# A change to a kernel

A Trainium2 kernel in Tile. Each change is traced through the code before it is run; then its result is given, and at the end why.

## The inputs

From the reference program:

~~~python
D_MODEL = 1024
BATCH = 1
SEQ = 1024
DEPTH = 2
DEC_BATCH = 8
DEC_SEQ = 4
PAST_LEN = 1024
PAGE_SIZE = 128
N_A_LAYERS = DEPTH // 2
N_B_LAYERS = DEPTH - N_A_LAYERS
GLA_HEADS = 4
GLA_QK = D_MODEL // 2
GLA_V = D_MODEL
GLA_DK = GLA_QK // GLA_HEADS
GLA_DV = GLA_V // GLA_HEADS
GLA_LR = 16
GLA_TAU = 16.0
GLA_CHUNK = 64
GLA_IN = 2 * GLA_QK + 2 * GLA_V + GLA_LR
HEAD_DIM = 128
N_KV = 4
Q_PER_KV = 2
N_QH_GROUP = N_KV * Q_PER_KV
DIL_GROUPS = ((128, 1), (512, 4), (2048, 16))
N_GROUPS = len(DIL_GROUPS)
MAX_WINDOW = max(w for w, _ in DIL_GROUPS)
ROPE_DIM = HEAD_DIM // 4
ROPE_THETA = 500000.0
FFN_HIDDEN = ((8 * D_MODEL + 3 * 256 - 1) // (3 * 256)) * 256
PLE_DIM = 256
EPS = 1e-6
NEG_INF = -1e30
kernel_name = 'yoco_gla_dilated_swa_decode_step'
_drawn_inputs = setup_inputs
def setup_inputs(seed: int = 0) -> dict:
    key = jax.random.key(seed)
    keys = iter(jax.random.split(key, 32))
    def nrm(shape, scale):
        return jax.random.normal(next(keys), shape, jnp.float32) * scale
    def gain(shape):
        return 1.0 + nrm(shape, 0.02)
    buf = min(MAX_WINDOW, PAST_LEN)
    return {
        'x_prompt': nrm((BATCH, SEQ, D_MODEL), 1.0),
        'x_sample': nrm((DEC_BATCH, DEC_SEQ, D_MODEL), 1.0),
        'p_prompt': nrm((DEPTH, BATCH, SEQ, PLE_DIM), 1.0),
        'p_sample': nrm((DEPTH, DEC_BATCH, DEC_SEQ, PLE_DIM), 1.0),
        'state_gla': nrm((N_A_LAYERS, DEC_BATCH, GLA_HEADS, GLA_DK, GLA_DV), 0.5),
        'cache_k': nrm((DEC_BATCH, buf, N_KV, HEAD_DIM), 1.0),
        'cache_v': nrm((DEC_BATCH, buf, N_KV, HEAD_DIM), 1.0),
        'a_norm': gain((N_A_LAYERS, D_MODEL)),
        'a_w_in': nrm((N_A_LAYERS, D_MODEL, GLA_IN), D_MODEL ** -0.5),
        'a_w_gk_up': nrm((N_A_LAYERS, GLA_LR, GLA_QK), GLA_LR ** -0.5),
        'a_b_gk': nrm((N_A_LAYERS, GLA_QK), 0.1),
        'a_onorm': gain((N_A_LAYERS, GLA_DV)),
        'a_w_o': nrm((N_A_LAYERS, GLA_V, D_MODEL), GLA_V ** -0.5),
        'kv_norm': gain((D_MODEL,)),
        'w_kv': nrm((D_MODEL, 2 * N_KV * HEAD_DIM), D_MODEL ** -0.5),
        'k_norm': gain((HEAD_DIM,)),
        'b_norm': gain((N_B_LAYERS, D_MODEL)),
        'b_w_q': nrm((N_B_LAYERS, D_MODEL, N_GROUPS * N_QH_GROUP * HEAD_DIM), D_MODEL ** -0.5),
        'b_q_norm': gain((N_B_LAYERS, HEAD_DIM)),
        'b_w_o': nrm((N_B_LAYERS, N_QH_GROUP * HEAD_DIM, D_MODEL), (N_QH_GROUP * HEAD_DIM) ** -0.5),
        'f_norm': gain((DEPTH, D_MODEL)),
        'f_w_in': nrm((DEPTH, D_MODEL, 2 * FFN_HIDDEN), D_MODEL ** -0.5),
        'f_w_out': nrm((DEPTH, FFN_HIDDEN, D_MODEL), FFN_HIDDEN ** -0.5),
        'e_norm': gain((DEPTH, D_MODEL)),
        'e_w_proj': nrm((DEPTH, PLE_DIM, D_MODEL), PLE_DIM ** -0.5),
        'e_w_gate': nrm((DEPTH, D_MODEL, D_MODEL), D_MODEL ** -0.5),
    }
def setup_inputs(seed=0):
    import zlib
    import numpy as np
    out = dict(_drawn_inputs(seed))
    spreads = {}
    factors = {'a_onorm': 5.166,
     'kv_norm': 2.72,
     'k_norm': 2.813,
     'b_norm': 8.0,
     'b_q_norm': 8.0,
     'f_norm': 3.468,
     'e_norm': 8.0}
    for name, (base, spread) in spreads.items():
        noise = np.random.default_rng([zlib.crc32(name.encode()), seed]).standard_normal(out[name].shape)
        drawn = base * np.exp(spread * noise) if base else spread * noise
        out[name] = __import__('jax').numpy.asarray(drawn.astype(out[name].dtype))
    for name, factor in factors.items():
        out[name] = (out[name] * factor).astype(out[name].dtype)
    return out
~~~

## The kernel

This version passes the check below. Parts that the changes do not touch are left out, as marked.

~~~python
from contextlib import ExitStack
import concourse.bass as bass
import concourse.tile as tile
from concourse import mybir
from concourse._compat import with_exitstack
from concourse.masks import make_identity
F32 = mybir.dt.float32
F32R = mybir.dt.float32r
BF16 = mybir.dt.bfloat16
I32 = mybir.dt.int32
AF = mybir.ActivationFunctionType
ALU = mybir.AluOpType
AX = mybir.AxisListType
PSUM = bass.MemoryType.PSUM
DRAM = bass.MemoryType.DRAM
NP, NS = 1024, 32
T = NP + NS
CW = T // 3
D = 1024
KT = D // 128
NH = 22
EPS = 1e-6
SC = 128 ** -0.5
FCH = [4, 4, 4, 4, 3, 3]
HT = T // 2
HC = HT // 2
AFTER = 2
EP_AT = (3, 5, 6)
QB = 4
@with_exitstack
def yoco_step_kernel(
    ctx: ExitStack, tc: tile.TileContext,
    x_t, p_t, gains, gk_up_w, w_a, w_lr, w_oa, w_kv, w_q, w_ob, w_fi, w_fo, w_ep, w_eg, s0_in, ck, cv,
# ... lines 34 to 36 left out
):
    nc = tc.nc
    const = ctx.enter_context(tc.tile_pool(name="const", bufs=1))
    wp = ctx.enter_context(tc.tile_pool(name="wp", bufs=2))
    xh_stack = ExitStack()
    raw_stack, mma_stack, mmb_stack, mq_stack = (ExitStack() for _ in range(4))
    def psum(name, stack=ctx, **k):
        return stack.enter_context(tc.tile_pool(name=name, **dict(dict(bufs=1, space=PSUM), **k)))
# ... lines 45 to 47 left out
        def tile(self, *a, **k):
            self.n += 1
            return self.pools[self.n % len(self.pools)].tile(*a, **k)
    sm = Turns(psum("sma"), psum("smb"))
    mm = Turns()
    raws = Turns(ctx.enter_context(tc.tile_pool(name="raw0", bufs=1)))
    def open_products():
        raws.pools.append(raw_stack.enter_context(tc.tile_pool(name="raw1", bufs=1)))
        mm.pools, mm.n = [psum("mma", mma_stack), psum("mmb", mmb_stack, side="right")], 0
    def hand_over():
        mma_stack.close()
        mm.pools.pop(0)
        return psum("mq", mq_stack, bufs=3)
    def close_products():
        raws.pools.pop()
        raw_stack.close()
        mma_stack.close()
        mmb_stack.close()
    dr = ctx.enter_context(tc.tile_pool(name="dr", bufs=1, space=DRAM))
    def v3(t):
        return t[:].rearrange("p (c n) -> p c n", c=3)
    gt = const.tile([128, 64], F32, name="gt")
    nc.scalar.dma_start(gt, gains)
    ones = const.tile([128, 128], F32, name="ones")
    nc.vector.memset(ones, 1.0)
    epsb = const.tile([128, 1], F32, name="epsb")
    nc.vector.memset(epsb, EPS)
    ones_r = const.tile([128, 128], F32R, name="ones_r")
    nc.vector.tensor_copy(ones_r, ones)
# ... lines 77 to 82 stand in the diff
    XH, XL = [], []
    xh_pool = []
    def open_x():
        xh_pool[:] = [xh_stack.enter_context(tc.tile_pool(name="xhl", bufs=16, side="right"))]
    def xtile(name, dtype=F32R):
        return xh_pool[0].tile([128, T], dtype, tag="x", name=name)
    def new_x():
# ... lines 90 to 96 stand in the diff
    Ad = [dr.tile([128, T], F32, name=f"Ad{k}") for k in range(KT)]
    Kd = [dr.tile([128, T], F32, name=f"Kd{k}") for k in range(4)]
    Vd = dr.tile([T, 512], F32, name="Vd")
    def split(hi, lo, x, g=None):
        if g is None:
            nc.scalar.copy(hi, x)
            nc.vector.tensor_tensor(lo, x, hi.bitcast(F32), op=ALU.subtract)
# ... lines 104 to 147 stand in the diff
            xh, xl = x[n]
            for i, (a, b) in enumerate(((hi, xh), (hi, xl), (lo, xh))):
                for c in range(2):
                    nc.tensor.matmul(ps[:, c, :HC], a[:, k, :], b[:, c * HC:(c + 1) * HC],
                                     start=(first and k == 0 and i == 0), stop=(k == len(xs) - 1 and i == 2),
                                     skip_group_check=not first)
    def v2(ap):
        return ap.rearrange("p (c n) -> p c n", c=2)
    def renorm(k, x, g, s=slice(0, T)):
        split(XH[k][:, s], XL[k][:, s], x[:, s], gcol(g + k))
    def like(t, s, ps):
        return t[:, s] if len(ps.shape) == 2 else t[:, s].rearrange("p (c n) -> p c n", c=3)
    def square_sum(ssq, x, first, tmp, bufs=1):
        if first:
            nc.scalar.activation(ssq, x, AF.Square)
        else:
            t = tmp.tile([128, T], F32, tag="sq", name="sq", bufs=bufs)
            nc.scalar.activation(t, x, AF.Square)
            nc.vector.tensor_tensor(ssq, ssq, t, op=ALU.add)
    def norm_done(ssq, n=D):
        for c in range(3):
            s = slice(c * CW, (c + 1) * CW)
            p = sm.tile([128, CW], F32, tag="sm", name="p_n")
# ... lines 171 to 176 stand in the diff
        lo = wp.tile([128, 8, 128], F32R, tag="wlo", name="wlo")
        n = kt * 128
        nc.sync.dma_start(raw[:, :n], src)
        split(*(t[:].rearrange("p k m -> p (k m)")[:, :n] for t in (hi, lo)), raw[:, :n])
        return hi, lo
    def proj(w, xh, xl):
        hi, lo = w
        ps = mm.tile([128, 3, 512], F32, tag="mm", name="mm")
        n = len(xh)
        for k in range(n):
            for i, (a, b) in enumerate(((hi, xh), (hi, xl), (lo, xh))):
                for c in range(3):
                    nc.tensor.matmul(
                        ps[:, c, :CW], a[:, k, :], b[k][:, c * CW:(c + 1) * CW],
                        start=(k == 0 and i == 0), stop=(k == n - 1 and i == 2),
                    )
        return ps[:, :, :CW]
    def pieces(w, xh, xl, last):
        if not last:
            yield slice(0, T), proj(w, xh, xl)
            return
        hi, lo = w
        n = len(xh)
        for c in range(3):
            s = slice(c * CW, (c + 1) * CW)
            ps = mm.tile([128, 3, 512], F32, tag="mm", name="mm")[:, 0, :CW] if c == 0 else sm.tile([128, CW], F32, tag="sm", name="mm")
            for k in range(n):
                for i, (a, b) in enumerate(((hi, xh), (hi, xl), (lo, xh))):
                    nc.tensor.matmul(ps, a[:, k, :], b[k][:, s], start=(k == 0 and i == 0), stop=(k == n - 1 and i == 2))
            yield s, ps
    def scaled(dst, ps, early=False):
        if early:
            nc.scalar.copy(v3(dst), ps)
            nc.vector.tensor_tensor(dst, dst, rstd, op=ALU.mult)
        else:
            nc.vector.tensor_tensor(v3(dst), ps, v3(rstd), op=ALU.mult)
    def rows(dst, src, four=None):
        for g in range(2):
            p = sm.tile([128, 4, 128], F32, tag="sm", name="p_t")
            for i in range(4):
                j = 4 * g + i
                nc.tensor.transpose(p[:, i], src[:, j * 128:(j + 1) * 128], ident)
            nc.scalar.copy(dst[:, 4 * g:4 * g + 4], p)
        p = sm.tile([128, 4, 128], F32, tag="sm", name="p_t")
        n, last = 32, src[:, NP:]
        if four is not None:
            n, last = 128, four
            nc.scalar.copy(last[:].rearrange("p (q t) -> p q t", q=4), src[:, None, NP:].to_broadcast([128, 4, 32]))
        nc.tensor.transpose(p[:n, 0], last, ident)
        nc.scalar.copy(dst[:n, 8], p[:n, 0])
    def load_x():
        first = []
        lr = mm.tile([128, 3, 512], F32, tag="mm", name="mm")
        with tc.tile_pool(name="xi", bufs=1) as xi:
            xs = [xi.tile([128, T], F32, name=f"x{k}") for k in range(KT)]
            ssq = xi.tile([128, T], F32, name="ssq0")
            wl = xi.tile([128, 8, 32], F32, name="wl")
            nc.sync.dma_start(wl[:].rearrange("p k m -> p (k m)"), w_lr)
            wg = xi.tile([128, 8, 32], F32, name="wg")
            nc.vector.tensor_tensor(wg, wl, gt[:, G_A:G_A + 8, None].to_broadcast([128, 8, 32]), op=ALU.mult)
            for k in range(KT):
                nc.sync.dma_start(xs[k], x_t[k])
                for c in range(3):
                    nc.tensor.matmul(lr[32 * c:32 * c + 32, c, :CW], wg[:, k], xs[k][:, c * CW:(c + 1) * CW],
                                     start=(k == 0), stop=(k == 7), tile_position=(0, 32 * c))
                if k < 2:
                    first.append(wtile(w_a[4 * k]))
                if k == 0:
                    new_x()
                renorm(k, xs[k], G_A)
            for k in range(KT):
                square_sum(ssq, xs[k], k == 0, xi, 3)
            norm_done(ssq)
        return lr, first
    def gla(lr, first):
        st = ExitStack()
        stb = ExitStack()
        gc = st.enter_context(tc.tile_pool(name="gc", bufs=1))
        gp = st.enter_context(tc.tile_pool(name="gp", bufs=1))
        gb = stb.enter_context(tc.tile_pool(name="gb", bufs=1, side="right"))
        def et(name):
            return gp.tile([128, T], F32, tag="e", name=name, bufs=4)
# ... lines 259 to 270 left out
        pick = gc.tile([128, 2, 32], F32, name="pick")
# ... lines 272 to 293 left out
                    p = sm.tile([128, CW], F32, tag="sm", name="p_z")
# ... lines 295 to 349 left out
        def head_core(h, hd):
# ... lines 351 to 359 left out
                p = sm.tile([128, 4, 128], F32, tag="sm", name="p_a")
# ... lines 361 to 366 left out
            p = sm.tile([32, 32], F32, tag="sm", name="p_a4")
            nc.tensor.matmul(p, k_in[:, NP:], q_in[:, NP:], start=True, stop=True)
            nc.vector.copy_predicated(att4, causal4, p)
            pq = sm.tile([128, 2, 256], F32, tag="sm", name="p_q")
# ... lines 371 to 376 left out
            po4 = sm.tile([128, 2, 32], F32, tag="sm", name="p_o4")
# ... lines 378 to 387 left out
            for j in range(8):
                p = sm.tile([128, 256], F32, tag="sm", name="p_u")
# ... lines 390 to 395 left out
                po = sm.tile([128, 2, 128], F32, tag="sm", name="p_o")
                for i in range(2):
                    v = slice(i * 128, (i + 1) * 128)
# ... lines 399 to 401 left out
                nc.scalar.copy(o[:, :, j * 128:(j + 1) * 128], po)
                S = n
                if j % 2 == 0:
                    q = slice(16 * j, 16 * j + 32)
                    p = sm.tile([128, 2, 256], F32, tag="sm", name="p_us")
                    nc.tensor.matmul(p, kr[q, 8], vm[q], start=True, stop=True, tile_position=(16 * j, 0))
                    for i in range(2):
                        nc.vector.scalar_tensor_tensor(S0[:, j + i], S0[:, j + i], dec[:, 16 + j + i:17 + j + i], p[:, i],
                                                       op0=ALU.mult, op1=ALU.add)
            nc.sync.dma_start(st_prompt[h], S)
            nc.sync.dma_start(st_sample[h], S0[:].rearrange("p b v -> p (b v)"))
        def head_gate(h, hd):
            sr = hd["sr"] = []
            for i in range(2):
                ps = proj(wtile(w_a[16 + 2 * h + i]), XH, XL)
# ... lines 417 to 419 left out
                sr.append(r)
        def head_norm(h, hd):
            o, sr = hd["o"], hd["sr"]
            s0, s1 = et("os0"), et("os1")
            nc.scalar.activation(s0, o[:, 0], AF.Square)
            nc.scalar.activation(s1, o[:, 1], AF.Square)
            nc.vector.tensor_tensor(s0, s0, s1, op=ALU.add)
            for c in range(3):
                s = slice(c * CW, (c + 1) * CW)
                p = sm.tile([128, CW], F32, tag="sm", name="p_n")
                nc.tensor.matmul(p, ones, s0[:, s], start=True, stop=True)
                nc.scalar.activation(s1[:, s], p, AF.Sqrt, scale=1.0 / 256, bias=epsb)
                nc.vector.reciprocal(s1[:, s], s1[:, s])
            for i in range(2):
                nc.vector.scalar_tensor_tensor(o[:, i], o[:, i], gcol(G_ON + i), sr[i], op0=ALU.mult, op1=ALU.mult)
                nc.vector.tensor_tensor(o[:, i], o[:, i], s1, op=ALU.mult)
                nc.sync.dma_start(Od[2 * h + i], o[:, i])
        prev = None
        for h in range(4):
            if h == 0:
                decays((0,))
            qk = head_qk(h)
            hd = head_in(h, *qk)
            head_v(h, hd)
            if 0 < h < 3:
                head_gate(h - 1, prev)
                head_norm(h - 1, prev)
            head_core(h, hd)
            if h < 3:
                decays((h + 1,))
            if h == 3:
                stb.close()
                head_gate(2, prev)
                head_norm(2, prev)
# ... lines 454 to 471 stand in the diff
            def pt(p, name):
                return p.tile([128, 2, 512], F32, tag="pp", name=name)
# ... lines 474 to 480 stand in the diff
                nc.scalar.copy(v2(u[:, a]), al[:, :, :HC])
                one_of_seven(6, be, w, X7, True)
                add(u[:, b], be, u[:, a])
                one_of_seven(2, al, w, X7, False)
                nc.vector.tensor_tensor(v2(s[:, a]), al[:, :, :HC], v2(rstd[:, a]), op=ALU.mult)
                one_of_seven(7, be, w, X7, False)
                add(v[:, a], be, u[:, a])
                one_of_seven(5, ga, w, X7, True)
                add(g[:, b], ga, v[:, a])
                one_of_seven(4, be, w, X7, False)
                add(g[:, a], be, u[:, a])
                one_of_seven(3, ga, w, X7, False)
                add(s[:, b], ga, u[:, b])
                nc.vector.tensor_tensor(s[:, b], s[:, b], rstd[:, b], op=ALU.mult)
                nc.vector.tensor_tensor(g, g, rstd, op=ALU.mult)
# ... lines 496 to 521 stand in the diff
                return
            nc.sync.dma_start(Xr[m], X[m])
# ... lines 524 to 589 stand in the diff
                    nc.vector.tensor_tensor(like(X[m], s, p), p, like(X[m], s, p), op=ALU.add)
                    if last:
# ... lines 592 to 605 stand in the diff
                    nc.scalar.copy(v3(t), p)
                nc.vector.tensor_tensor(like(t, s, p), like(t, s, p) if m == 0 else p, like(rstd, s, p), op=ALU.mult)
                nc.scalar.activation(t[:, s], t[:, s], AF.Sigmoid)
                nc.vector.tensor_tensor(t[:, s], t[:, s], pe[m][:, s], op=ALU.mult)
                nc.vector.tensor_tensor(X[m][:, s], X[m][:, s], t[:, s], op=ALU.add)
# ... lines 611 to 617 stand in the diff
    def qk_head(chunks, g, tab, tp, dst, pre, late, classes=False, early=False):
        def flush():
            while late:
                late.pop(0)()
        def finish(s, q, t, th, tl):
            p = sm.pools[0].tile([128, CW], F32, tag="sm", name="p_n")
            nc.tensor.matmul(p, ones_r, th, start=True, stop=False)
            nc.tensor.matmul(p, ones_r, tl, start=False, stop=True)
            nc.scalar.activation(t, p, AF.Ln, scale=1.0 / 128, bias=epsb)
            nc.scalar.activation(t, t, AF.Exp, scale=-0.5)
            if not classes:
                nc.vector.scalar_tensor_tensor(dst[:, s], q, g, t, op0=ALU.mult, op1=ALU.mult)
                return
            e = min(s.stop, NP) - s.start
            u = slice(s.start // 4, (s.start + e) // 4)
            nc.vector.scalar_tensor_tensor(
                dst[:, :NP].rearrange("p (r u) -> p u r", r=4)[:, u], q[:, :e].rearrange("p (u r) -> p u r", r=4), g,
                t[:, :e].rearrange("p (u r) -> p u r", r=4), op0=ALU.mult, op1=ALU.mult)
            if e < CW:
                nc.vector.scalar_tensor_tensor(dst[:, NP:], q[:, e:], g, t[:, e:], op0=ALU.mult, op1=ALU.mult)
        def rotate():
            t = tp.tile([64, T], F32, tag="hs", name="hs")
            nc.vector.stream_shuffle(t[32:64], dst[:32], [(a + 16) % 32 for a in range(32)])
            nc.vector.tensor_tensor(t[:32], t[32:64], tab[32:64], op=ALU.mult)
            nc.vector.tensor_tensor(dst[:32], dst[:32], tab[:32], op=ALU.mult)
            nc.vector.tensor_tensor(dst[:32], dst[:32], t[:32], op=ALU.add)
        for c, ps in chunks:
            flush()
            s = slice(c * CW, (c + 1) * CW)
            q, t, th, tl = (tp.tile([128, CW], F32R if n in ("hth", "htl") else F32, tag=n, name=n, bufs=3 if n == "hq" else 2)
                            for n in ("hq", "ht", "hth", "htl"))
            if early:
                nc.scalar.copy(q, ps)
            nc.vector.tensor_tensor(q, q if early else ps, rstd[:, s], op=ALU.mult)
            with tc.issue_after(pre.ins):
                nc.scalar.activation(t, q, AF.Square)
            split(th, tl, t)
            late.append(lambda a=(s, q, t, th, tl): finish(*a))
        late.append(rotate)
# ... lines 657 to 661 left out
    def shared_kv(X, ssq, tp):
        with tc.tile_pool(name="kvp", bufs=1) as kvp:
            tab = rope_table(kvp)
            new_x()
            for k in range(KT):
                renorm(k, X[k], G_KV)
            norm_done(ssq)
# ... lines 669 to 678 left out
            for h in range(4):
                cols = slice(h * 128, (h + 1) * 128)
                if h == 3:
                    mq = hand_over()
# ... lines 683 to 698 left out
    class Mixer:
        def __init__(self, st, mq):
            def pool(name, bufs, **k):
                return st.enter_context(tc.tile_pool(name=name, bufs=bufs, **k))
# ... lines 703 to 724 left out
        def head(self, h):
# ... lines 726 to 731 left out
            src = Vd[:NP, cols].rearrange("(h p r) c -> h p r c", h=2, r=4)
# ... lines 733 to 736 left out
        def proj(self, w, xh, xl):
            hi, lo = w
            n = len(xh)
            for c in range(3):
                s = slice(c * CW, (c + 1) * CW)
                ps = self.mq.tile([128, CW], F32, tag="mq", name="mm")
                for k in range(n):
                    for i, (a, b) in enumerate(((hi, xh), (hi, xl), (lo, xh))):
                        nc.tensor.matmul(ps, a[:, k, :], b[k][:, s], start=(k == 0 and i == 0), stop=(k == n - 1 and i == 2))
                yield c, ps
# ... lines 747 to 760 left out
        def attend(self, slot, q):
# ... lines 762 to 822 left out
                    held[:] = [pop.tile([128, 2, 256], F32, tag="sm", name="p_o")]
# ... lines 824 to 842 left out
                    held[:] = [pop.tile([128, 4, 128], F32, tag="sm", name="p_o")]
# ... lines 844 to 853 left out
            last = None
            for step in [dilated(r) for r in range(4)] + [near_by(g) for g in range(4)] + [None]:
# ... lines 856 to 859 left out
                last = step
            nc.sync.dma_start(Ad[slot][:, :NP], o)
        def sample(self, h, half):
# ... lines 863 to 867 left out
            s1 = sc.tile([128, 144], F32, tag="sc", name="p_ss")
# ... lines 869 to 886 left out
            nc.scalar.activation(e, e, AF.Exp, scale=-1.0, bias=stt[:, 0, 0:1], accum_out=stt[:, 0, 1:2])
# ... lines 888 to 894 left out
            nc.scalar.activation(w, stt[:, 0:3, 0], AF.Exp, scale=-1.0, bias=m)
            l = sp.tile([128, 4], F32, tag="ls", name="ls")
            nc.vector.tensor_tensor(l[:, :3], w, stt[:, 0:3, 1], op=ALU.mult)
            nc.vector.tensor_reduce(l[:, 3:4], l[:, :3], axis=AX.X, op=ALU.add)
            nc.vector.reciprocal(l[:, 3:4], l[:, 3:4])
            nc.vector.tensor_tensor(l[:, 0:1], w[:, 0:1], l[:, 3:4], op=ALU.mult)
            nc.vector.tensor_scalar(e, e, l[:, 0:1], None, op0=ALU.mult)
            pt = sp.tile([128, 6, 128], F32, tag="pts", name="pts")
            p = tr.tile([128, 4, 128], F32, tag="tr", name="p_ts")
            for a in range(4):
                nc.tensor.transpose(p[:, a], e[:, a * 128:(a + 1) * 128], ident)
            nc.scalar.copy(pt[:, 0:4], p)
            p = tr.tile([128, 2, 128], F32, tag="tr", name="p_ts")
            nc.tensor.transpose(p[:, 0], e[:, 512:640], ident)
            nc.tensor.transpose(p[:16, 1], e[:, 640:656], ident)
            nc.scalar.copy(pt[:, 4], p[:, 0])
            nc.scalar.copy(pt[:16, 5], p[:16, 1])
            po = self.po.tile([128, 128], F32, tag="sm", name="p_os")
            for a in range(5):
                vv = sp.tile([128, 512], F32, tag="vv", name="vv", bufs=2)
                nc.sync.dma_start(vv, cv[h, half, a])
                for q, b, rs in quads():
                    nc.tensor.matmul(po[rs], pt[:, a, rs], vv[:, q * 128:(q + 1) * 128], start=(a == 0), stop=False,
                                     tile_position=(0, 32 * q))
            nc.tensor.matmul(po, pt[:16, 5], vn, start=False, stop=True)
            ot = sp.tile([128, 128], F32, tag="ots", name="ots")
            nc.scalar.copy(ot, po)
            p = tr.tile([128, 128], F32, tag="tr", name="p_ts")
            nc.tensor.transpose(p, ot, ident)
            nc.vector.tensor_reduce(
                self.os[:, 2 * h:2 * h + 2, 4 * half:4 * half + 4].rearrange("p i b t -> p b i t"),
                p[:].rearrange("p (b g i t) -> p b i t g", b=4, g=4, i=2)[:, :, :, :, :3], axis=AX.X, op=ALU.add)
            if half:
                for i in range(2):
                    k = 2 * h + i
                    nc.sync.dma_start(Ad[k][:, NP:], self.os[:, k].rearrange("p b t -> p (b t)"))
    def mixer(mq):
        with ExitStack() as st:
            mx = Mixer(st, mq)
            q = mx.queries(0)
            mx.loads()
            for s in range(8):
                if s and s % 2 == 0:
                    mx.head(s // 2)
                mx.attend(s, q)
                if s % 2:
                    for half in range(2):
                        mx.sample(s // 2, half)
# ... lines 943 to 977 stand in the diff
    import numpy as np
    f32 = np.float32
    t = np.arange(128)
    causal = (t[:, None] <= t[None, :]).astype(np.int32)
    s = np.arange(32)
    causal4 = ((s[:, None] <= s[None, :]) & (s[:, None] // 4 == s[None, :] // 4)).astype(np.int32)
    bm = (t[:, None] % 32 // 4 == 2 * (t[:, None] // 32) + np.arange(2)[None, :]).astype(f32)
    pick = np.stack([(t[:, None] % 32 == s[None, :]) & (s[None, :] // 4 == 4 * c + t[:, None] // 32) for c in range(2)], 1)
    freqs = np.power(f32(500000.0), -np.arange(16, dtype=f32) * f32(2.0) / f32(32)).astype(f32)
    pos = np.concatenate([np.arange(1024), 1024 + s % 4]).astype(f32)
    ang = (pos[None, :] * freqs[:, None]).astype(f32).astype(np.float64)
    cos, sin = np.cos(ang).astype(f32), np.sin(ang).astype(f32)
    rope = np.concatenate([cos, cos, -sin, sin])
    by_class = np.concatenate([np.arange(1024).reshape(256, 4).T.reshape(-1), np.arange(1024, T)])
    def add(ok):
        return np.where(ok, 0.0, -1e30).astype(f32)
    q, k = t[:, None], np.arange(256)[None, :] - 128
    mask_a = add((k <= q) & (q - k <= 128))
    mb = []
    for h in range(2):
        d = 128 * h + t[:, None] - np.arange(128 * (h + 1))[None, :]
        mb += [add((d >= 0) & (d <= 128)), add((d >= 0) & (d % 4 == 0))]
# ... lines 1000 to 1003 left out
    for row in range(128):
        if row % 32 < 24:
            win, dil = ((128, 1), (512, 4), (2048, 16))[row % 32 // 8]
            d = 1024 + row % 4 - pos_key
            ms[row] = add((d % dil == 0) & (d >= 0) & (d <= win) & ((own < 0) | (own == row // 32)))
    return {'c_causal': causal, 'c_causal4': causal4, 'c_bm': bm, 'c_pick': pick.astype(f32), 'c_rope': np.stack([rope, rope[:, by_class]]),
            'c_mask_a': mask_a, 'c_mask_b': np.concatenate(mb, axis=1), 'c_mask_s': ms}
def _layout(g):
    import numpy as np
    g = {n: np.asarray(a) for n, a in g.items()}
    def tiles(w):
        k, m = w.shape
        return w.reshape(k // 128, 128, m // 128, 128).transpose(2, 1, 0, 3).reshape(m // 128, 128, k)
# ... lines 1017 to 1019 left out
    d['x_t'] = np.concatenate([g['x_prompt'][0], g['x_sample'].reshape(32, 1024)]).T.reshape(8, 128, T)
    d['p_t'] = np.stack([np.concatenate([g['p_prompt'][i, 0], g['p_sample'][i].reshape(32, 256)]).T.reshape(2, 128, T)
# ... lines 1022 to 1026 left out
    d['w_a'] = tiles(g['a_w_in'][0][:, :3072])
    d['w_lr'] = np.pad(g['a_w_in'][0][:, 3072:].reshape(8, 128, 16).transpose(1, 0, 2), ((0, 0), (0, 0), (0, 16))).reshape(128, 256)
    d['w_oa'] = tiles(g['a_w_o'][0])
    d['w_kv'] = tiles(g['w_kv'])
    order = [gr * 8 + h * 2 + i for h in range(4) for i in range(2) for gr in range(3)]
    d['w_q'] = tiles(g['b_w_q'][0])[order]
    d['w_ob'] = tiles(g['b_w_o'][0])
    d['w_fi'] = np.stack([tiles(w) for w in g['f_w_in']])
    d['w_fo'] = np.stack([tiles(w) for w in g['f_w_out']])
    d['w_ep'] = np.stack([tiles(w) for w in g['e_w_proj']])
# ... lines 1037 to 1052 left out
def kernel(**inputs):
# ... lines 1054 to 1060 left out
    for name, a in _layout(inputs).items():
        arrays[f"in_{name}_dram"] = a
        args.append(nc.dram_tensor(f"in_{name}_dram", a.shape, _mybir.dt.from_np(a.dtype), kind="ExternalInput").ap())
    for i, shape in enumerate(_OUT_SHAPES):
        args.append(nc.dram_tensor(f"out_{i}_dram", shape, F32, kind="ExternalOutput").ap())
# ... lines 1066 to 1070 left out
~~~

## The check

Each version is built for the chip and then run in the instruction-level simulator with its race detector on. The run must end, and the outputs must be finite and agree with the reference within bounds. A version can fail by a data race, a semaphore race, a deadlock, NaN or inf, wrong values, a read of memory that it has not written, or a refusal by the build. The simulator fills memory that was never written with NaN and refuses most reads of bytes that still belong to an earlier tile. Tile gives a tile its slot at its first write; tiles of one tag take their slots in the order in which the code first writes them, while other ready work may be reordered; a deadlock over slots is found when the kernel is built. The race detector takes semaphore waits and drains, with what follows from them, as order. Queue order serves between TensorE's matmuls and transposes, except in the row-tile case below; on another engine it does not order a compute instruction's write after an earlier compute instruction's read, whatever the distance. It also counts as data races, when nothing orders them, two engines on one PSUM bank and 32-partition quadrant, reads included; two matmuls from different row tiles of one tiling mode into one bank and quadrant; and two Pool instructions in which different Q7 cores both read or both write the same 16 partitions, the cores being counted from each operand's start partition. A wait on an engine's compute instruction covers its earlier compute instructions. Most reads of SBUF or PSUM bytes last written under another tensor's name are refused, padding included.

## Change 1, to the kernel above

~~~diff
--- before.py
+++ after.py
@@ -77,6 +77,7 @@
     ident = const.tile([128, 128], F32, name="ident")
     make_identity(nc, ident)
     rstd = const.tile([128, T], F32, name="rstd")
+    rcol = const.tile([128, 16], F32, name="rcol")
     def gcol(i):
         return gt[:, i:i + 1]
     G_A, G_F, G_E, G_KV, G_B, G_ON, G_K, G_Q, G_GK = 0, (8, 16), (24, 32), 40, 48, 56, 58, 59, 60
@@ -90,7 +91,7 @@
         XH[:] = [xtile(f"XH{k}") for k in range(KT)]
         XL[:] = [xtile(f"XL{k}") for k in range(KT)]
     Xd = [dr.tile([128, T], F32, name=f"Xd{k}") for k in range(KT)]
-    Xp = [dr.tile([128, T], F32, name=f"Xp{k}") for k in range(KT)]
+    Pd = [dr.tile([128, T], F32, name=f"Pd{k}") for k in range(2 * KT)]
     Xr = [dr.tile([128, T], F32, name=f"Xr{k}") for k in range(KT)]
     Gd = [dr.tile([128, T], F32, name=f"Gd{k}") for k in range(NH)]
     Od = [dr.tile([128, T], F32, name=f"Od{k}") for k in range(KT)]
@@ -104,44 +105,52 @@
         else:
             nc.scalar.activation(hi, x, AF.Copy, scale=g)
             nc.vector.scalar_tensor_tensor(lo, x, g, hi.bitcast(F32), op0=ALU.mult, op1=ALU.subtract)
-    def seven_weights(pool, src1, src2):
+    def seven_weights(out, get, src1, src2):
         r1, r2 = (raws.tile([128, 1024], F32, tag="raw", name="raw") for _ in range(2))
         nc.sync.dma_start(r1, src1)
         nc.sync.dma_start(r2, src2)
         a11, a12, a21, a22 = r1[:, :512], r1[:, 512:], r2[:, :512], r2[:, 512:]
+        hi, lo = (wp.tile([128, 8, 128], F32R, tag=t, name=t) for t in ("whi", "wlo"))
+        split(*(t[:].rearrange("p k m -> p (k m)") for t in (hi, lo)), r1)
+        out[1], out[2] = (hi[:, :4], lo[:, :4]), (hi[:, 4:], lo[:, 4:])
+        yield
+        pool = get()
         s1, s2, s3, s4 = (pool.tile([128, 512], F32, tag=f"S{n}", name=f"S{n}") for n in range(1, 5))
         def parts(n, x):
             hi, lo = (pool.tile([128, 4, 128], F32R, tag=f"{a}{n}", name=f"{a}w") for a in "hl")
             split(*(t[:].rearrange("p k m -> p (k m)") for t in (hi, lo)), x)
-            return hi[:], lo[:]
-        hi, lo = (wp.tile([128, 8, 128], F32R, tag=t, name=t) for t in ("whi", "wlo"))
-        split(*(t[:].rearrange("p k m -> p (k m)") for t in (hi, lo)), r1)
-        out = {1: (hi[:, :4], lo[:, :4]), 2: (hi[:, 4:], lo[:, 4:])}
+            out[n] = hi[:], lo[:]
         nc.vector.tensor_tensor(s1, a21, a22, op=ALU.add)
         nc.vector.tensor_tensor(s2, s1, a11, op=ALU.subtract)
-        out[6] = parts(6, s2)
+        parts(6, s2)
+        yield
         nc.vector.tensor_tensor(s3, a11, a21, op=ALU.subtract)
-        out[7] = parts(7, s3)
-        out[5] = parts(5, s1)
-        out[4] = parts(4, a22)
+        parts(7, s3)
+        parts(5, s1)
+        parts(4, a22)
         nc.vector.tensor_tensor(s4, a12, s2, op=ALU.subtract)
-        out[3] = parts(3, s4)
-        return out
-    def seven_tokens(x1, x2, tiles, temp):
+        parts(3, s4)
+        yield
+    def seven_tokens(out, x1, x2, tiles, temp):
         a, b = slice(0, HT), slice(HT, T)
+        bo = tiles("B1")
+        split(bo[:, a], bo[:, b], x1[:, a])
+        out[1] = bo[:, a], bo[:, b]
+        yield
+        def parts(x, n1, n2):
+            hi, lo = tiles("Bh"), tiles("Bl")
+            split(hi, lo, x)
+            out[n1], out[n2] = (hi[:, a], lo[:, a]), (hi[:, b], lo[:, b])
         t12, t34 = temp("t12"), temp("t34")
         nc.vector.tensor_tensor(t12[:, a], x1[:, b], x1[:, a], op=ALU.subtract)
         nc.vector.tensor_tensor(t12[:, b], x2[:, b], t12[:, a], op=ALU.subtract)
-        bo = tiles("B1")
-        split(bo[:, a], bo[:, b], x1[:, a])
-        out = {1: (bo[:, a], bo[:, b])}
+        parts(t12, 5, 6)
+        yield
         nc.vector.tensor_tensor(t34[:, a], x2[:, b], x1[:, b], op=ALU.subtract)
         nc.vector.tensor_tensor(t34[:, b], x2[:, a], t12[:, b], op=ALU.subtract)
-        for x, n1, n2 in ((t12, 5, 6), (x2, 2, 3), (t34, 7, 4)):
-            hi, lo = tiles("Bh"), tiles("Bl")
-            split(hi, lo, x)
-            out[n1], out[n2] = (hi[:, a], lo[:, a]), (hi[:, b], lo[:, b])
-        return out
+        parts(x2, 2, 3)
+        parts(t34, 7, 4)
+        yield
     def one_of_seven(n, ps, w, xs, first):
         hi, lo = w[n]
         for k, x in enumerate(xs):
@@ -171,6 +180,23 @@
             nc.tensor.matmul(p, ones, ssq[:, s], start=True, stop=True)
             nc.scalar.activation(rstd[:, s], p, AF.Sqrt, scale=1.0 / n, bias=epsb)
             nc.vector.reciprocal(rstd[:, s], rstd[:, s])
+    def norm_spread(ssq, dg, n=D):
+        blocks = [(j, min(128, T - 128 * j)) for j in range(9)]
+        p = sm.tile([128, 9], F32, tag="sm", name="p_c")
+        for j, m in blocks:
+            nc.tensor.matmul(p[:m, j:j + 1], ssq[:, 128 * j:128 * j + m], ones[:, :1], start=True, stop=True)
+        for r, c in ((slice(0, 128), slice(0, 8)), (slice(0, 32), slice(8, 9))):
+            nc.scalar.activation(rcol[r, c], p[r, c], AF.Sqrt, scale=1.0 / n, bias=epsb[r])
+            nc.vector.reciprocal(rcol[r, c], rcol[r, c])
+        nc.vector.tensor_tensor(dg[:, :NP].rearrange("p (j n) -> p j n", j=8), ident[:, None, :].to_broadcast([128, 8, 128]),
+                                rcol[:, :8, None].to_broadcast([128, 8, 128]), op=ALU.mult)
+        nc.vector.tensor_tensor(dg[:32, NP:], ident[:32, :32], rcol[:32, 8:9].to_broadcast([32, 32]), op=ALU.mult)
+        for g in range(3):
+            s = slice(512 * g, min(T, 512 * g + 512))
+            q = sm.tile([128, 512], F32, tag="sm", name="p_r")[:, :s.stop - s.start]
+            for j, m in blocks[4 * g:4 * g + 4]:
+                nc.tensor.matmul(q[:, 128 * j - s.start:128 * j - s.start + m], ones[:m], dg[:m, 128 * j:128 * j + m], start=True, stop=True)
+            nc.scalar.copy(rstd[:, s], q)
     def wtile(src, kt=8):
         raw = raws.tile([128, 1024], F32, tag="raw", name="raw")
         hi = wp.tile([128, 8, 128], F32R, tag="whi", name="whi")
@@ -454,18 +480,27 @@
                 head_gate(3, hd)
             prev = hd
         return st, et, lambda: head_norm(3, hd)
-    def mix_out(half, src, w_o, hl, get, evac, other=None):
-        H_, L_ = hl
+    def out_split(src, hi, lo, stage):
+        t = stage("ot")
+        nc.sync.dma_start(t, src)
+        split(hi, lo, t)
+    def first_half(et, rest):
+        xp = sx.enter_context(tc.tile_pool(name="xp", bufs=8, side="right"))
+        X = [xp.tile([128, T], F32, tag="X", name=f"X{m}") for m in range(KT)]
+        H_, L_ = [xtile(f"OH{k}") for k in range(4)], [xtile(f"OL{k}") for k in range(4)]
+        H2, L2 = [xtile(f"OH{k}") for k in range(4, 8)], [xtile(f"OL{k}") for k in range(4, 7)]
         for k in range(4):
-            t = get("ot")
-            nc.sync.dma_start(t, src[4 * half + k])
-            split(H_[k], L_[k], t)
+            out_split(Od[k], H_[k], L_[k], et)
         for m in range(KT):
-            for s, p in pieces(wtile(w_o[m][:, half * 512:half * 512 + 512], 4), H_[:4], L_[:4], half == 1 and m == 7):
-                evac(m, s, p)
-            if other and m == other[0]:
-                other[1]()
-    def gated(i, pool, X7, temp):
+            nc.sync.dma_start(X[m], x_t[m])
+            for s, p in pieces(wtile(w_oa[m][:, :512], 4), H_, L_, False):
+                nc.vector.tensor_tensor(v3(X[m]), p, v3(X[m]), op=ALU.add)
+            if m == AFTER:
+                rest()
+        for k in range(3):
+            out_split(Od[4 + k], H2[k], L2[k], et)
+        return xp, X, H2, L2
+    def gated(i, w0, pool, X7, temp):
         with ExitStack() as st:
             pa, pb, pc = (psum(n, st, **k) for n, k in (("pa", {}), ("pb", {}), ("pc", dict(side="right"))))
             a, b = slice(0, HT), slice(HT, T)
@@ -474,7 +509,11 @@
             def add(dst, ps, other):
                 nc.vector.tensor_tensor(v2(dst), ps[:, :, :HC], v2(other), op=ALU.add)
             for j in range(NH):
-                w = seven_weights(pool, w_fi[i, j], w_fi[i, NH + j])
+                w = w0
+                if j:
+                    w = {}
+                    for _ in seven_weights(w, lambda: pool, w_fi[i, j], w_fi[i, NH + j]):
+                        pass
                 al, be, ga = pt(pa, "al"), pt(pb, "be"), pt(pc, "ga")
                 u, v, s, g = temp("u"), temp("v"), temp("s"), temp("g")
                 one_of_seven(1, al, w, X7, True)
@@ -496,26 +535,38 @@
                 nc.scalar.activation(s, s, AF.Silu)
                 nc.vector.tensor_tensor(g, g, s, op=ALU.mult)
                 nc.sync.dma_start(Gd[j], g)
-    def block(i, sx, src, w_o, gla_scope=None):
-        def first(m, s, ps):
-            x = et("xf")
-            nc.sync.dma_start(x, x_t[m])
-            nc.vector.tensor_tensor(v3(x), ps, v3(x), op=ALU.add)
-            nc.sync.dma_start(Xp[m], x)
-        if gla_scope is not None:
-            st, et, rest = gla_scope
-            mix_out(0, src, w_o, (XH, XL), et, first, (AFTER, rest))
-            st.close()
-        xp = sx.enter_context(tc.tile_pool(name="xp", bufs=8, side="right"))
-        sb, sw = ExitStack(), ExitStack()
-        bg = sb.enter_context(tc.tile_pool(name="bg", bufs=12, side="right"))
-        w7 = sw.enter_context(tc.tile_pool(name="w7", bufs=1))
+    def block(i, xp, X, H_, L_, src, w_o, pick):
+        sw = ExitStack()
+        lstack = ExitStack()
+        lp = lstack.enter_context(tc.tile_pool(name="lt", bufs=6))
+        def lt(name, dtype=F32):
+            return lp.tile([128, T], dtype, tag="t", name=name)
         def xt(name):
             return xp.tile([128, T], F32, tag="X", name=name)
-        def bt(name, dtype=F32):
-            return bg.tile([128, T], dtype, tag="b", name=name)
-        X = {}
-        ssq, X7 = bt("ssq"), {}
+        pw = []
+        def w7():
+            if not pw:
+                lstack.close()
+                pw.append(sw.enter_context(tc.tile_pool(name="w7", bufs=1)))
+            return pw[0]
+        L_ = L_ + [lt("OL7", F32R)]
+        out_split(src, H_[3], L_[3], lt)
+        ps_ = [lt(f"p{k}") for k in range(2)]
+        for k in range(2):
+            nc.sync.dma_start(ps_[k], p_t[i, k])
+        ssq = lt("ssq")
+        X7 = [{} for _ in range(4)]
+        def embed(m):
+            raw = raws.tile([128, 1024], F32, tag="raw", name="raw")
+            nc.sync.dma_start(raw[:, :256], w_ep[i, m])
+            ps = mm.tile([128, 3, 512], F32, tag="mm", name="mm")
+            for k in range(2):
+                for c in range(3):
+                    nc.tensor.matmul(ps[:, c, :CW], raw[:, 128 * k:128 * k + 128], ps_[k][:, c * CW:(c + 1) * CW],
+                                     start=(k == 0), stop=(k == 1))
+            t = lt("pe")
+            nc.scalar.copy(v3(t), ps[:, :, :CW])
+            nc.sync.dma_start(Pd[8 * i + m], t)
         def second(m, s, p):
             nc.vector.tensor_tensor(like(X[m], s, p), p, like(X[m], s, p), op=ALU.add)
             if s.stop < T:
@@ -524,66 +575,75 @@
             if m == 0:
                 nc.scalar.activation(ssq, X[m], AF.Square)
             else:
-                t = bt("sq")
+                t = lt("sq")
                 nc.scalar.activation(t, X[m], AF.Square)
                 nc.vector.tensor_tensor(ssq, ssq, t, op=ALU.add)
             nc.scalar.activation(X[m], X[m], AF.Copy, scale=gcol(G_F[i] + m))
+        def tokens(k):
+            return seven_tokens(X7[k], X[k], X[k + 4], lambda name: pick(k, name), xt if k else lt)
+        w0 = {}
+        later = None
+        for n, m in enumerate((0, 4, 1, 5, 2, 6, 3, 7)):
+            w = wtile(w_o[m][:, 512:], 4)
+            if n == 7:
+                weights = seven_weights(w0, w7, w_fi[i, 0], w_fi[i, NH])
+                next(weights)
+            for s, p in pieces(w, H_, L_, n == 7):
+                second(m, s, p)
+            if later is not None:
+                for _ in tokens(later):
+                    pass
+                later = None
             if m > 3:
-                k = m - 4
-                if k == 3:
-                    norm_done(ssq)
-                left = [7, 0, 7, 2][k]
-                def tile_(name):
-                    nonlocal left
-                    left -= 1
-                    return xtile(name) if left >= 0 else bt(name, F32R)
-                X7[k] = seven_tokens(X[k], X[m], tile_, xt if k else bt)
-        H_, L_ = ([xtile(f"O{a}{k}") for k in range(4)] for a in "HL")
-        for k in range(4):
-            t = xtile("ot", F32)
-            nc.sync.dma_start(t, src[4 + k])
-            split(H_[k], L_[k], t)
-        for m in range(KT):
-            X[m] = xt(f"X{m}")
-            nc.sync.dma_start(X[m], Xp[m])
-        for m in (0, 4, 1, 5, 2, 6, 3, 7):
-            for s, p in pieces(wtile(w_o[m][:, 512:], 4), H_, L_, m == 7):
-                second(m, s, p)
+                later = m - 4
+            for e in ((0, 1), (2,), (3,), (4,), (5,), (6,), (7,), ())[n]:
+                embed(e)
+        last = tokens(3)
+        next(last)
+        next(last)
+        dg = xt("dg")
+        norm_spread(ssq, dg)
+        next(weights)
+        next(last)
+        next(weights)
         mma_stack.close()
         mmb_stack.close()
-        gated(i, w7, [X7[k] for k in range(4)], xt)
+        gated(i, w0, w7(), X7, xt)
+        GS = []
+        for a in range(FCH[0]):
+            t = xt("gr")
+            nc.sync.dma_start(t, Gd[a])
+            GS.append(t)
         sw.close()
         mm.pools, mm.n = [psum("mma", mma_stack), psum("mmb", mmb_stack, side="right")], 0
         tp = sx.enter_context(tc.tile_pool(name="tp", bufs=1))
         ssq = tp.tile([128, T], F32, name="ssq")
         def tmp(name, tag="s", bufs=4):
             return tp.tile([128, T], F32, tag=tag, name=name, bufs=bufs)
-        X = [xt(f"X{m}") for m in range(KT)]
         pe = {}
-        def embed(m):
-            ps = proj(wtile(w_ep[i, m], 2), pH, pL)
+        def load_pe(m):
             pe[m] = tmp("pe")
-            nc.scalar.copy(v3(pe[m]), ps)
+            nc.sync.dma_start(pe[m], Pd[8 * i + m])
         m0 = 0
         for n in FCH:
             last = m0 + n == NH
             GH, GL = [], []
             for a in range(n):
-                t = tmp("gr")
-                nc.sync.dma_start(t, Gd[m0 + a])
-                GH.append(bt("GH", F32R) if last else xtile("GH"))
-                GL.append(bt("GL", F32R) if last else xtile("GL"))
+                if m0:
+                    t = tmp("gr")
+                    nc.sync.dma_start(t, Gd[m0 + a])
+                else:
+                    t = GS[a]
+                GH.append(pick("last" if last else "chunk", "GH"))
+                GL.append(pick("last" if last else "chunk", "GL"))
                 split(GH[a], GL[a], t)
             if m0 == 0:
+                X = [xt(f"X{m}") for m in range(KT)]
                 for m in range(KT):
                     nc.sync.dma_start(X[m], Xr[m])
             if last:
-                new_x()
-                pH, pL = ([bt(a, F32R) for _ in range(2)] for a in ("pH", "pL"))
-                for k in range(2):
-                    t = tmp("pt")
-                    nc.sync.dma_start(t, p_t[i, k])
-                    split(pH[k], pL[k], t)
+                XH[:] = [pick("XH", f"XH{k}") for k in range(KT)]
+                XL[:] = [pick("XL", f"XL{k}") for k in range(KT)]
             for m in range(KT):
                 w = wtile(w_fo[i, m][:, m0 * 128:(m0 + n) * 128], n)
                 for s, p in pieces(w, GH, GL, last and m == 7):
@@ -592,14 +652,11 @@
                         renorm(m, X[m], G_E[i], s)
                 if last and m:
                     square_sum(ssq, X[m - 1], m == 1, tp)
-                if last and m in EP_AT:
-                    embed(EP_AT.index(m))
             m0 += n
         square_sum(ssq, X[7], False, tp)
         norm_done(ssq)
         for m in range(KT):
-            if m not in pe:
-                embed(m)
+            load_pe(m)
             t = tmp("pg")
             for s, p in pieces(wtile(w_eg[i, m]), XH, XL, m == 7):
                 if m == 0:
@@ -611,7 +668,6 @@
                 nc.sync.dma_start((Xd if i == 0 else y_t)[m][:, s], X[m][:, s])
             if i == 0:
                 square_sum(ssq, X[m], m == 0, tp)
-        sb.close()
         return X, ssq, tp
     def ln_exp_set():
         return tc.keep_in_program_order(nc.scalar.preload_act_table_set("natural_log_exp_and_others"))
@@ -943,35 +999,60 @@
                 if s < 7:
                     q = mx.queries(s + 1)
             xh_stack.close()
-            hp = st.enter_context(tc.tile_pool(name="hp", bufs=1, side="right"))
-            H_ = [hp.tile([128, T], F32R, name=f"OH{k}") for k in range(4)]
-            L_ = [hp.tile([128, T], F32R, name=f"OL{k}") for k in range(4)]
+            xp = sx.enter_context(tc.tile_pool(name="xp", bufs=8, side="right"))
+            op = sx.enter_context(tc.tile_pool(name="op", bufs=8, side="right"))
+            X = [xp.tile([128, T], F32, tag="X", name=f"X{m}") for m in range(KT)]
+            H_, L_ = ([op.tile([128, T], F32R, tag="o", name=f"O{a}{k}") for k in range(4)] for a in "HL")
             for k in range(4):
-                t = hp.tile([128, T], F32, tag="ot", name="ot", bufs=4)
-                nc.sync.dma_start(t, Ad[k])
-                split(H_[k], L_[k], t)
+                out_split(Ad[k], H_[k], L_[k], lambda name: mx.pool.tile([128, T], F32, tag="q", name=name, bufs=QB))
             for m in range(KT):
-                x = hp.tile([128, T], F32, tag="xf", name="xf", bufs=4)
-                nc.sync.dma_start(x, Xd[m])
+                nc.sync.dma_start(X[m], Xd[m])
                 for c, ps in mx.proj(wtile(w_ob[m][:, :512], 4), H_, L_):
                     s = slice(c * CW, (c + 1) * CW)
-                    nc.vector.tensor_tensor(x[:, s], ps, x[:, s], op=ALU.add)
-                nc.sync.dma_start(Xp[m], x)
+                    nc.vector.tensor_tensor(X[m][:, s], ps, X[m][:, s], op=ALU.add)
+        return xp, op, X
+    sx = ExitStack()
     open_products()
     open_x()
-    scope = gla(*load_x())
-    sx = ExitStack()
-    X, ssq, tp = block(0, sx, Od, w_oa, gla_scope=scope)
+    st, et, rest = gla(*load_x())
+    xp, X, H_, L_ = first_half(et, rest)
+    st.close()
+    sb = ExitStack()
+    bg = sb.enter_context(tc.tile_pool(name="bg", bufs=12, side="right"))
+    n1 = [2]
+    def pick0(what, name):
+        if what in (0, 3, "chunk", "XH", "XL"):
+            return xtile(name)
+        if what == 1 and n1[0]:
+            n1[0] -= 1
+            return xtile(name)
+        return bg.tile([128, T], F32R, tag="b", name=name)
+    X, ssq, tp = block(0, xp, X, H_, L_, Od[7], w_oa, pick0)
+    sb.close()
     mq = shared_kv(X, ssq, tp)
     sx.close()
     close_products()
-    mixer(mq)
+    xp, op, X = mixer(mq)
+    bg2 = sx.enter_context(tc.tile_pool(name="bg2", bufs=20, side="right"))
+    def in_op(name):
+        return op.tile([128, T], F32R, tag="o", name=name)
+    def in_bg2(name, dtype=F32R):
+        return bg2.tile([128, T], dtype, tag="b", name=name)
+    H_, L_ = [in_bg2(f"OH{k}") for k in range(4, 8)], [in_bg2(f"OL{k}") for k in range(4, 7)]
+    for k in range(3):
+        out_split(Ad[4 + k], H_[k], L_[k], lambda name: in_bg2(name, F32))
     mq_stack.close()
     open_products()
-    open_x()
-    block(1, sx, Ad, w_ob)
+    n2 = [1]
+    def pick1(what, name):
+        if what in (0, "XH"):
+            return in_op(name)
+        if what == 1 and n2[0]:
+            n2[0] -= 1
+            return in_op(name)
+        return in_bg2(name)
+    block(1, xp, X, H_, L_, Ad[7], w_ob, pick1)
     sx.close()
-    xh_stack.close()
     close_products()
 _OUT_SHAPES = [(8, 128, T), (4, 128, 256), (4, 128, 2048), (4, 128, T), (T, 512)]
 def _constants():
~~~

### Trace

1. The diff, hunk by hunk.
- Const: `rcol` [128,16] F32, 64 bytes.
- DRAM: `Xp` goes, `Pd` (16 tiles) comes.
- `seven_weights` and `seven_tokens` become generators that fill `out`; `get` supplies the pool late.
- `norm_spread`: PSUM tiles `p_c` and `p_r` on tag "sm", plus `rcol`, `dg`, `rstd`.
- `mix_out` becomes `out_split` and `first_half`; `xp` opens on the right before `st.close()`.
- `gated` takes `w0` for j = 0.
- `block`: pool `lt` (6 slots, tag "t"), `w7()`, `embed` into `Pd`, delayed `tokens`, `GS`, `pick`.
- `mixer`: `hp` is replaced by `xp` and `op` on `sx`.
- Main: `bg` (12), `bg2` (20), `pick0`, `pick1`.

2. Is the space enough? In block 0 the right side holds 16+8+12 = 36 tiles of 4224 bytes, or 152064. The left side holds `wp` 16384, two raw pools 8192 and `w7` 4*2048 + 10*2048 = 28672. The printed const tiles are 256+512+32+512+512+4224+64 = 6112. The sum is 211424, against about 208 KiB (about 212,800), leaving about 1,400 bytes. Before the change it was 211360. `lt` is 25344, less than `w7`, and opens in its place. `tp` takes 4224+16896+4224 = 25344. Block 1 has 8+8+20 = 36 tiles on the right, the same sum. In `mixer`, `hp` was 4+4+4+4 = 16 tiles and `xp`+`op` are 16. It fits there.

3. `first_half` opens `xp` (33792 bytes) while `gc` and `gp` still stand. `gb` left the right side at `stb.close()`. The sizes of `gc`, `gp` and `gb` lie in left-out lines, so this total cannot be formed. It stays a residual risk.

4. `xhl` slots, block 0. OH0-3 and OL0-3 take 8, OH4-7 and OL4-6 take 7, making 15 of 16, once the `XH`/`XL` readers of `head_gate(3, hd)` end. In the block the first eight are free: 7 live, 9 free. Each `seven_tokens` asks for `B1` and three `Bh`/`Bl` pairs, 7 tiles. k=0 takes 7 (14). k=1 takes 2 under `n1` (16) and 5 from `bg`; k=2 takes 7 from `bg`, so 12 of 12. k=3 needs 7 from `xhl`. Do the O tiles still hold them? `last = tokens(3)` is first advanced after the loop, past the `pieces` of m=7, the last reader of those seven. Exactly 7 become free, with no cycle.

5. Block 1. `op` has 8 slots: k=0 takes 7, k=1 takes 1 by `n2`. `bg2` has OH4-7 and OL4-6 (7), then 6 for k=1 and 7 for k=2, so 20 of 20; the three staging tiles end with their splits. k=3 takes the 7 freed by the O tiles. At the last chunk the earlier GH/GL (6), new ones (6) and XL (8) make 20, with XH in `op` 8. That holds.

6. `lt` slots. First writes run `ot`, OL7, p0, p1, `ssq`, then `pe` and `sq`. Four tiles stay live (OL7, p0, p1, ssq), leaving two. At n=2, `tokens(0)` holds `t12` and `t34` together: exactly two. The `pe` tiles before it end with their DMA to `Pd`, `sq` with its add. Nothing in `tokens(0)` waits on a later "t" tile.

7. `xp` slots: X0-X7 fill 8. k=0 takes its temporaries from `lt`, so X0 and X4 are released by it. k=1 at n=4 takes those two; X1 and X5 follow, then k=2, k=3 and `dg` have room. First-write order for the tail is `t12` (second `next(last)`), `dg`, `t34`. `t12` waits for nothing later. After `gated`, `GS` uses 4 slots; its splits precede the `Xr` loads in code, so the eight new X tiles get slots.

8. Does any live `lt` tile survive `lstack.close()`? `get()` first runs at the second `next(weights)`, after `norm_spread(ssq, dg)`, the last reader of `ssq`. OL7 ends with m=7 and p0/p1 with `embed(7)` at n=6. Afterwards `temp` is `xt` for k=3. No one asks `lp` again.

9. Raws and weights. At n=7, `wtile(w_o[7])` takes one raw pool, then `r1`, `r2` take both and are held to `parts(3, s4)`. `embed` for n=7 is `()`, and no `wtile` comes between. `whi`/`wlo` have two slots: m=7's and w0's. All of w0's keys 1,2 / 6 / 7,5,4,3 are filled by three advances; X7[3] gets 1 / 5,6 / 2,3,7,4 by three.

10. `norm_spread` by hand. j=0: out `p_c[:128, 0:1]` = ssq[:,0:128]^T times ones, the sum per token. j=8: m=32, out `p_c[:32, 8:9]`. Each is a single start/stop group; a later `start` clears bits, not data. Activation reads rows 0-127 of columns 0-7 and rows 0-31 of column 8, all written. `dg` is written in [:, :1024] and [:32, 1024:1056]. For g=2, s is 1024:1056, q has 32 columns and contracts over 32 partitions, inside the written part. q = sum over p of diag = rstd of that token, on all partitions. Off-diagonals are 0 times finite. Does the K=32 matmul share a bank with a K=128 one? It has its own `p_r` tile, and a slot is reused only after the earlier reader is done. PSUM is read here only by ScalarE and written only by TensorE; each matmul output is fp32 and one bank at most (512 columns), as the Trainium skill's PSUM page demands.

11. `embed`: `w_ep` tiles are [128, 256], column 128k+m, so `raw[:, 128k:128k+128]` is the right stationary block. Each c has its own bank with `start=(k == 0)`. Both operands are plain F32. All eight m are covered by the tuple ((0,1),(2,),…,(7,)). `Pd[8*i+m]` is written before `load_pe(m)` reads it, and i=1 uses separate tiles.

12. Values around the residual. `X[m]` gets x_t plus the first half, then `second` adds `w_o[m][:, 512:]`; the `Xr` store comes before the scaling by gcol. In block 1, `X[m]` is loaded from `Xd` and adds `w_ob` halves likewise. Od[6] and Od[7] come from `rest()` at m=2, before `out_split(Od[4 + k])` and Od[7]. The H_/L_ lists are 4 and 3, and `L_ + [lt("OL7")]` makes four; H_[3] is written by `out_split` in the block.

13. Stack order. `sb.close()` removes `bg`, top of the right side, before `shared_kv`. `sx` then closes `tp`, `xp`, before `close_products` removes `raw1`. In `mixer`, `xp` and `op` outlive `st`, but stand on `sx`, after `xh_stack.close()`. Whether `Mixer` sets `self.pool` and a tag "q" of [128,T] lies in left-out lines; `QB` points to such a use, but the printed lines do not show it.

14. Weighing. No printed line leads to a fault. The remaining risks are the unseen `gc`/`gp` sizes under an early `xp` (a build refusal) and `mx.pool`. The riskiest new access is k=3's seven tiles in slots held by the O tiles; it is closed by `last = tokens(3)` standing after the `pieces` loop. The forecast is a pass.

Verdict before the run: it passes the check (chance of passing: 79 in 100).

### Result

The version passed the check. It also gave the right result on a Trainium2 chip.

## Why change 1 passed

A near version deadlocked:

~~~text
DeadlockException: Deadlock detected!
Tile raw_4601 (needed by I-4603, InstDMACopy from kernel.py::110) is waiting for a slot of tag 'raw' (without tag= or offset=, a tile's tag is its name) of pool 'raw1' (bufs=1); all of that tag's slots are held by raw_4252.
Tile raw_4306 (needed by I-4307, InstDMACopy from kernel.py::561) is waiting for a slot of tag 'raw' (without tag= or offset=, a tile's tag is its name) of pool 'raw0' (bufs=1); all of that tag's slots are held by raw_4251.
If the tiles on a line above must be live at the same time, raise bufs= for their tag or give some of them another tag.
  line 1146, in kernel: with _tile.TileContext(nc) as tc:
~~~

From that version to this one:

~~~diff
--- before.py
+++ after.py
@@ -597,5 +597,6 @@
             if m > 3:
                 later = m - 4
-            embed(n)
+            for e in ((0, 1), (2,), (3,), (4,), (5,), (6,), (7,), ())[n]:
+                embed(e)
         last = tokens(3)
         next(last)
~~~

The easiest break is in block's last trip. At n = 7, `next(weights)` fills `r1` and `r2`, taking the only slot of each raw pool. `r1` is last read by the `s4` subtract, which the third `next(weights)` issues. The `S` tiles lie in `w7`, which `w7()` opens after `lstack.close()`, so they likely take the bytes of the `lt` tiles and must wait for these to end.

The kept line is `for e in ((0, 1), (2,), (3,), (4,), (5,), (6,), (7,), ())[n]:`. It finishes all eight `embed` calls by n = 6, so nothing after that first advance needs a raw slot until both are read out.

The near version called `embed(n)`, so `embed(7)` stood behind the advance. Its message shows `raw_4306` waiting for `raw0`, held by `raw_4251`, likely `r1`. That embed could not write its `pe`, an `lt` tile; `w7` could not get its bytes; `r1` could not be read out: a cycle. `raw_4601`, needed by a copy at kernel.py::110 and waiting for `raw_4252` (likely `r2`), is likely a later weight load in the same jam. The message names only the raw slots; the link through the reused bytes is read from the code. The rule, one slot per raw pool and first writes in code order, comes from the code, the message and the stated Tile rules.

The trace in hindsight. Step 9 decided it: it has `r1` and `r2` holding both raw pools while the n = 7 entry is `()`. Step 8 supplies the other half, with `embed(7)` at n = 6, before `lstack.close()`. Neither joins them into the cycle, and step 14 ranks the k = 3 tiles riskiest instead.

Step 9 is slightly false at "held to `parts(3, s4)`": `r1` is last read by the subtract that makes `s4`, and `r2` by `parts(4, a22)`.

Steps 3 and 13 rested on left-out lines. The pass settles both: `xp` fits beside `gc` and `gp`, and `mx.pool` with tag "q" works. It also settles the margin of step 2, whose const total used printed tiles only.

To carry over. When a generator loads staging tiles early and reads them out after a pool swap, check that no call between takes the same single-slot tag, above all one that writes into the pool being closed.
